# A change to a kernel

A Trainium2 kernel in Tile. Each change is traced through the code before it is run; then its result is given, and at the end why.

## The inputs

From the reference program:

~~~python
D_MODEL = 1024
BATCH = 1
SEQ = 256
DEPTH = 2
MEM_LEN = 256
ROPE_THETA = 500000.0
Q_BLOCK = 128
MLA_HEADS = 8
MLA_NOPE = 64
MLA_ROPE = 32
MLA_V = 64
MLA_Q_LORA = 384
MLA_KV_LORA = 256
DIFF_HEADS = 8
DIFF_D = 64
DIFF_ROT = DIFF_D // 4
MEM_HEADS = 4
MEM_HD = 128
N_BRANCH = 3
D_FF = 4 * D_MODEL
DEEPNORM_ALPHA = (2 * DEPTH) ** 0.25
DEEPNORM_BETA = (8 * DEPTH) ** -0.25
LN_EPS = 1e-5
MLA_OUT = MLA_HEADS * MLA_V
DIFF_QK = DIFF_HEADS * 2 * DIFF_D
DIFF_OUT = DIFF_HEADS * 2 * DIFF_D
MEM_OUT = MEM_HEADS * MEM_HD
BRANCH_W = MLA_OUT + DIFF_OUT + MEM_OUT
IN_SIZES = (MLA_Q_LORA, MLA_KV_LORA, MLA_ROPE, DIFF_QK, DIFF_QK, DIFF_OUT, MEM_OUT, N_BRANCH * D_MODEL)
N_IN = sum(IN_SIZES)
F32 = jnp.float32
PLE_DIM = 256
EPS = 1e-6
NEG = -1e30
TINY = 1e-30
SSD_W = D_MODEL
SSD_HEAD_DIM = 64
SSD_H = SSD_W // SSD_HEAD_DIM
SSD_G = 2
SSD_HG = SSD_H // SSD_G
SSD_N = 128
SSD_CONV = 5
SSD_XBC = SSD_W + 2 * SSD_G * SSD_N
SSD_CHUNK = 64
HG_W = D_MODEL
HG_HEAD_DIM = 128
def setup_inputs(seed=0):
    out = dict(first_inputs(seed))
    for name, value in second_inputs(seed + 1).items():
        if name != "x":
            out[name + "_2"] = value
    return out
def setup_inputs(seed=0):
    import zlib
    import numpy as np
    out = dict(_drawn_inputs(seed))
    spreads = {}
    factors = {'b_gate': 8.0,
     'mla_q_norm': 8.0,
     'mla_kv_norm': 8.0,
     'diff_subln': 5.19,
     'ssd_conv_b_2': 2.705,
     'ssd_d_2': 8.0,
     'ssd_norm_g_2': 4.259,
     'hg_lb_raw_2': 6.239,
     'hg_norm_g_2': 7.315,
     'ml_i_bias_2': 8.0,
     'ml_norm_g_2': 8.0,
     'norm_ffn_g_2': 3.172,
     'ffn_conv_b_2': 3.162,
     'final_norm_g_2': 2.755}
    for name, (base, spread) in spreads.items():
        noise = np.random.default_rng([zlib.crc32(name.encode()), seed]).standard_normal(out[name].shape)
        drawn = base * np.exp(spread * noise) if base else spread * noise
        out[name] = jnp.asarray(drawn.astype(out[name].dtype))
    for name, factor in factors.items():
        out[name] = (out[name] * factor).astype(out[name].dtype)
    return out
~~~

## The kernel

This version passes the check below. Parts that the changes do not touch are left out, as marked.

~~~python
import math
from contextlib import ExitStack
import numpy as np
import concourse.bass as bass
import concourse.tile as tile
from concourse import mybir
F32 = mybir.dt.float32
F32R = mybir.dt.float32r
BF16 = mybir.dt.bfloat16
I32 = mybir.dt.int32
AF = mybir.ActivationFunctionType
ALU = mybir.AluOpType
AX = mybir.AxisListType
PSUM = bass.MemoryType.PSUM
ADD, SUB, MUL, MAX, MIN = ALU.add, ALU.subtract, ALU.mult, ALU.max, ALU.min
P = 128
S = 256
D = 1024
DEPTH = 2
LN_EPS = 1e-5
EPS = 1e-6
TINY = 1e-30
ALPHA = (2 * DEPTH) ** 0.25
THETA = 500000.0
# ... lines 25 to 30 stand in the diff
C_U = 128
C_ONE = 256
C_L = 384
C_INVM = 512
C_INVD = 528
# ... lines 36 to 43 stand in the diff
    c[:, C_ID:C_ID + P] = np.eye(P)
    c[:, C_U:C_U + P] = i[:, None] <= i[None, :]
    c[:, C_ONE:C_ONE + P] = 1.0
    c[:, C_EPS] = EPS
    c[:, C_L:C_L + P] = i[:, None] >= i[None, :]
    c[:, C_INVM:C_INVM + 16] = THETA ** (-np.arange(0, 32, 2) / 32.0)
    c[:, C_INVD:C_INVD + 8] = THETA ** (-np.arange(0, 16, 2) / 16.0)
    c[:, C_HPI] = math.pi / 2
    s, t = i[:, None] % 32, np.arange(32)[None, :]
    c[:, C_MASK:C_MASK + 32] = s == t
# ... lines 54 to 60 stand in the diff
        self.parts, self.per = parts, per
    def __getitem__(self, key):
        p, k, *rest = key
        if isinstance(k, slice):
# ... lines 65 to 67 left out
            k, part = slice(a % n, (b - 1) % n + 1), self.parts[a // n]
        else:
            k, part = k % self.per, self.parts[k // self.per]
        return part[(p, k, *rest)]
class Kern:
    def __init__(self, ctx, tc, a, out, dbg=None):
# ... lines 74 to 76 left out
        self.V, self.A, self.T, self.G = nc.vector, nc.scalar, nc.tensor, nc.gpsimd
        pool = lambda n, b, **k: ctx.enter_context(tc.tile_pool(name=n, bufs=b, **k))
        self.pc = pool("const", 1)
        self.pw = pool("wgt", 2)
        self.pb = pool("big", 1)
        self.pm = pool("mid", 2)
        self.pt = pool("tiny", 4)
# ... lines 84 to 90 stand in the diff
        self.consts()
    def nm(self, n):
        self.nid += 1
        return f"{n}_{self.nid}"
    def slot(self, shape, dt=F32):
        assert int(np.prod(shape)) <= SLOT
        t = self.pb.tile([P, SLOT], dt, tag="s4", name=self.nm("s4"), bufs=self.nslot)
# ... lines 98 to 102 left out
    def tok(self, *shape):
        return Cat([self.slot((1,) + shape) for _ in range(2)], 1)
    def shape(self, t, shape):
        n = int(np.prod(shape))
        v = t[:, :n]
        if len(shape) == 2:
            v = v.rearrange("p (a b) -> p a b", a=shape[0])
# ... lines 110 to 121 stand in the diff
        return self.shape(t, shape)
    def pmm(self, shape):
        return self.psum("mm", shape, 3)
    def ptp(self, shape):
        return self.psum("tp", shape, 3)
    def ppo(self, shape):
        return self.psum("po", shape, 2)
    def dump(self, name, src):
        if name in self.dbg:
            if isinstance(src, tuple):
                for k in (0, 4):
                    self.nc.sync.dma_start(out=self.dbg[name][:, k:k + 4], in_=src[0][:, k:k + 4].bitcast(F32))
            else:
                self.nc.sync.dma_start(out=self.dbg[name], in_=src)
    def consts(self):
        nc, V = self.nc, self.V
        c = self.pc.tile([P, C_N], F32, name="cst")
        with self.tc.high_priority(20 * AHEAD):
            nc.sync.dma_start(out=c[:, :P], in_=self.a["consts"][:, :P])
        nc.sync.dma_start(out=c[:, P:], in_=self.a["consts"][:, P:])
# ... lines 142 to 155 stand in the diff
    def unit(self, parts, kt, n):
        if self.early:
            what, hl = self.early.pop(0)
            assert what == (str(parts), kt, n)
# ... lines 160 to 162 left out
        with self.tc.high_priority(AHEAD):
            for k in range(0, kt, per):
                m = min(per, kt - k)
                raw, h, l = (self.shape(self.pw.tile([P, 1024], dt, tag=tag, name=self.nm(tag), bufs=b), (m, n))
# ... lines 167 to 172 left out
                i.append(self.A.copy(out=h, in_=raw))
                i.append(self.V.tensor_tensor(out=l, in0=raw, in1=h.bitcast(F32), op=SUB))
                hs.append(h)
                ls.append(l)
        h, l = Cat(hs, per), Cat(ls, per)
        if self.fence:
            last = self.fence.pop(0)
            for n, x in enumerate(i):
# ... lines 181 to 183 left out
    def prefetch(self, parts, kt, n):
        with self.tc.high_priority(4 * AHEAD):
            self.early.append(((str(parts), kt, n), self.unit(parts, kt, n)))
    def mm(self, **k):
        return self.T.matmul(**k)
# ... lines 189 to 191 left out
        self.tc.add_manual_dep(ins.ins, after.ins.name, NOSYNC, reason="order")
    def dense_b(self, x, w, evac):
# ... lines 194 to 199 left out
        for c0 in range(0, n, step):
            cw = min(step, n - c0)
            h, l = self.unit(parts or [w[:, c0:c0 + cw]], nk, cw)
            for j in range(0, cw, 256):
# ... lines 204 to 206 left out
                for i in range(m):
                    o = j + i * P
                    for k in range(nk):
                        for q, (wt, xt) in enumerate(((h, xh), (h, xl), (l, xh))):
                            self.mm(out=ps[:tw, i], lhsT=wt[:, k, o:o + tw], rhs=xt[:, k],
                                          start=k == 0 and q == 0, stop=k == nk - 1 and q == 2)
                evac((c0 + j) // P, m, ps)
            yield
    def dense_a(self, x, cols, evac, last=False, first=False, then=None):
        xh, xl = x
        for ci, w in enumerate(cols):
# ... lines 218 to 222 left out
            tail = 2 if (last and ci == len(cols) - 1 or first and ci == 0) and len(starts) > 1 else 1
            groups = [[k0] for k0 in starts[:-tail]] + [starts[-tail:]]
            for group in groups:
                wts = [self.unit([w[k0 * P:min(nk, k0 + ku) * P]], min(ku, nk - k0), width) for k0 in group]
                if then is not None and ci == len(cols) - 1 and group[-1] == starts[-1]:
                    then()
                for tt in range(2):
                    for k0, (h, l) in zip(group, wts):
                        for k in range(k0, min(nk, k0 + ku)):
                            for q, (xt, wt) in enumerate(((xh, h), (xl, h), (xh, l))):
                                self.mm(out=pss[tt], lhsT=xt[:, k, tt * P:(tt + 1) * P], rhs=wt[:, k - k0],
# ... lines 234 to 236 left out
                yield
# ... lines 238 to 243 left out
    def mix(self, main, side, rate, rest=True):
        due, live = 0.0, True
        for _ in main:
            due += rate
            while live and due >= 1:
                due -= 1
                live = next(side, self) is not self
        if rest:
            self.run(side)
    def pipe(self, gens):
# ... lines 254 to 256 left out
        while live or more:
# ... lines 258 to 261 left out
            yield
    def weave(self, *gens):
        live = list(gens)
        while live:
            for g in list(live):
                if next(g, self) is self:
                    live.remove(g)
                else:
                    yield
    def seq(self, *gens):
        for g in gens:
            yield from g
    def split(self, xh, xl, src, scale=None):
        if scale is None:
            return (self.A.copy(out=xh, in_=src),
                    self.V.tensor_tensor(out=xl, in0=src, in1=xh.bitcast(F32), op=SUB))
        else:
            self.A.mul(out=xh, in_=src, mul=scale)
            self.V.scalar_tensor_tensor(out=xl, in0=src, scalar=scale, in1=xh.bitcast(F32), op0=MUL, op1=SUB)
    def copy(self, out, in_):
        self.evn += 1
        if self.evn % 2:
            self.V.tensor_copy(out=out, in_=in_)
        else:
            self.A.copy(out=out, in_=in_)
    def to_ch(self, block, nk, evac, tts=(0, 1), w=P):
        for tt in tts:
            for k0 in range(0, nk, 4):
                n = min(4, nk - k0)
                ps = self.ptp((n, P))
                for k in range(n):
                    self.tr(out=ps[:w, k], in_=block(tt, k0 + k), identity=self.ident)
                evac(tt, k0, n, ps[:w])
    def rsqrt(self, out, x, scale, eps, add=None):
        V = self.V
        n = x.shape[1]
        v, y, t = self.tiny((n,)), self.tiny((n,)), self.tiny((n,))
        V.tensor_scalar(out=v, in0=x, scalar1=-0.5 * scale, scalar2=-0.5 * eps if add is None else add, op0=MUL, op1=ADD)
        i = self.tiny((n,), I32)
        V.tensor_scalar(out=i, in0=v.bitcast(I32), scalar1=0x7FFFFFFF, scalar2=1, op0=ALU.bitwise_and,
                        op1=ALU.arith_shift_right)
        V.tensor_scalar(out=y.bitcast(I32), in0=i, scalar1=-1, scalar2=0x5F3759DF - 0x400000, op0=MUL, op1=ADD)
# ... lines 304 to 308 left out
            else:
                V.tensor_tensor(out=t, in0=y, in1=y, op=MUL)
                V.tensor_tensor(out=t, in0=t, in1=v, op=MUL)
                V.scalar_tensor_tensor(out=o, in0=t, scalar=1.5, in1=y, op0=ADD, op1=MUL)
# ... lines 313 to 319 stand in the diff
            self.nc.sync.dma_start(out=r[o:o + n], in_=v.rearrange("(n p) -> n p", p=P))
            offs.append((o, n))
            o += n
        ps = self.ptp((P,))
        self.tr(out=ps[:, :rows], in_=r[:rows], identity=self.ident[:rows, :rows])
        c = self.pc.tile([P, P], F32, tag="pcol" + tag, name=self.nm("pcol"), bufs=2)
        self.V.tensor_copy(out=c[:, :rows], in_=ps[:, :rows])
        return [c[:, o:o + n] for o, n in offs]
    def row_bc(self, vec):
        t = self.slot((D,))
        self.nc.sync.dma_start(out=t, in_=vec.rearrange("(o n) -> o n", o=1).broadcast_to([P, D]))
        return t
    def rope_tables(self):
        nc, V, A = self.nc, self.V, self.A
        n = 24
        pi = self.tiny((2,), I32)
        nc.sync.dma_start(out=pi, in_=self.a["positions"].rearrange("b (t p) -> p (b t)", p=P), allow_slow_non_contiguous=True)
        pf = self.tiny((2,))
        V.tensor_copy(out=pf, in_=pi)
        ang, k, r = (self.s2((2, n)) for _ in range(3))
        for tt in range(2):
            V.tensor_scalar(out=ang[:, tt], in0=self.c[:, C_INVM:C_INVM + n], scalar1=pf[:, tt:tt + 1], scalar2=None, op0=MUL)
        mg = 1.5 * 2.0 ** 23
        V.tensor_scalar(out=k, in0=ang, scalar1=1.0 / (2 * math.pi), scalar2=mg, op0=MUL, op1=ADD)
        V.tensor_scalar(out=k, in0=k, scalar1=mg, scalar2=None, op0=SUB)
        c1, c2 = 6.28125, 0.0019350051879882812
        c3 = 2 * math.pi - c1 - c2
        for q, cc in enumerate((c1, c2, c3)):
            V.scalar_tensor_tensor(out=r, in0=k, scalar=-cc, in1=ang if q == 0 else r, op0=MUL, op1=ADD)
        lim = 3.1415925
        V.tensor_scalar(out=r, in0=r, scalar1=lim, scalar2=-lim, op0=MIN, op1=MAX)
        sn, cs = self.s2((2, n)), self.s2((2, n))
        A.activation(out=sn, in_=r, func=AF.Sin)
        A.activation(out=r, in_=r, func=AF.Abs)
        A.activation(out=cs, in_=r, func=AF.Sin, scale=-1.0, bias=self.c[:, C_HPI:C_HPI + 1])
        self.rope = {}
        for half, o in ((16, 0), (8, 16)):
            t = self.pc.tile([P, 2, 2, 2, half], F32, name=f"rope{half}")
# ... lines 358 to 361 left out
    def rotate(self, x, tt, half):
        V = self.V
# ... lines 364 to 368 left out
        V.tensor_tensor(out=tf, in0=xr, in1=c.rearrange("p a b -> p (a b)").unsqueeze(1).to_broadcast([P, g, 2 * half]), op=MUL)
        for i in range(2):
            V.tensor_tensor(out=u[:, :, i], in0=x[:, :, (1 - i) * half:(2 - i) * half],
                            in1=s[:, i].unsqueeze(1).to_broadcast([P, g, half]), op=MUL)
        V.tensor_tensor(out=xr, in0=tf, in1=u.rearrange("p g a b -> p g (a b)"), op=ADD)
    def exps(self, sc, scale):
        m = sc.shape[1]
        mx, sm, r = self.tiny((m,)), self.tiny((m,)), self.tiny((m,))
        self.V.reduce_max(out=mx, in_=sc, axis=AX.X)
        self.V.tensor_scalar(out=mx, in0=mx, scalar1=-scale, scalar2=None, op0=MUL)
        e = self.s2((m, S))
        for i in range(m):
            self.A.activation(out=e[:, i], in_=sc[:, i], func=AF.Exp, bias=mx[:, i:i + 1], scale=scale,
                              accum_out=sm[:, i:i + 1])
        self.V.reciprocal(out=r, in_=sm)
        return e, r
    def pt_of(self, e):
        ps = self.ptp((2, S))
        for qt in range(2):
            for kt in range(2):
                self.tr(out=ps[:, kt, qt * P:(qt + 1) * P], in_=e[:, qt, kt * P:(kt + 1) * P], identity=self.ident)
        pT = self.s2((2, S))
        self.copy(pT, ps)
        return pT
    def scores(self, *pairs):
        scs = [self.ptp((2, S)) for _ in pairs]
        for qt in range(2):
            for sc, (q, k) in zip(scs, pairs):
                self.mm(out=sc[:, qt], lhsT=q[:, qt * P:(qt + 1) * P], rhs=k, start=True, stop=True)
        return scs
    def values(self, po, pT, v):
        for qt in range(2):
            for kt in range(2):
                self.mm(out=po[qt], lhsT=pT[:, kt, qt * P:(qt + 1) * P], rhs=v[kt], start=kt == 0, stop=kt == 1)
    def mem_kv(self, l):
# ... lines 404 to 407 left out
        return (self.dense_b(self.memT, w[:, :512], lambda j, m, ps: self.copy(kT[:, j:j + m], ps)),
                self.dense_a(self.memT, self.chunks(w[:, 512:]), lambda ci, tt, ps: self.copy(v[:, tt], ps), first=True))
    def load_ch(self, src, nk=8):
        t = self.tok(nk * P)
        for tt in range(2):
            self.nc.sync.dma_start(out=t[:, tt], in_=src[tt * P:(tt + 1) * P])
# ... lines 414 to 416 left out
    def splitter(self, x, ends=None):
        def evac(tt, k0, n, ps):
            hh, ll = (t[:, k0:k0 + n, tt * P:(tt + 1) * P] for t in x)
            i = self.split(hh, ll, ps)
            if ends is not None:
                ends.append(i)
        return evac
    def affine(self, xT, g, b, ends):
        def evac(tt, k0, n, ps):
            t = self.s2((n, P))
            hh, ll = (q[:, k0:k0 + n, tt * P:(tt + 1) * P] for q in xT)
            for k in range(n):
                c = slice(k0 + k, k0 + k + 1)
# ... lines 430 to 437 left out
        V, A = self.V, self.A
# ... lines 439 to 450 left out
        for tt in range(2):
# ... lines 452 to 455 left out
        V = self.V
        mv, rs = self.tiny((2,)), self.tiny((1,))
        V.bn_aggr(out=mv, in_=st[tt])
# ... lines 459 to 463 left out
    def first_layer(self, l, x, xT, last, filler):
        nc, V, A, T, a = self.nc, self.V, self.A, self.T, self.a
# ... lines 466 to 470 left out
        V.tensor_scalar(out=bg, in0=bg, scalar1=0.5, scalar2=None, op0=MUL)
        V.tensor_scalar(out=sub, in0=sub, scalar1=1.0 - lam0, scalar2=None, op0=MUL)
# ... lines 473 to 478 left out
        A.activation(out=lr, in_=lr, func=AF.Exp)
        nlam = self.pc.tile([P, 1], F32, tag="nlam", name=self.nm("nlam"), bufs=2)
        V.tensor_tensor(out=nlam, in0=lr[:, 1:2], in1=lr[:, 0:1], op=SUB)
        V.tensor_scalar(out=nlam, in0=nlam, scalar1=-lam0, scalar2=None, op0=ADD)
# ... lines 483 to 516 left out
        c0, cols = 640, []
# ... lines 518 to 535 left out
        for tt in range(2):
# ... lines 537 to 545 left out
        def plain(heads, q, k, v, width, scale, out):
            po = [self.ppo((heads, width)) for _ in range(2)]
# ... lines 548 to 560 left out
        def diff():
            po = [None]
# ... lines 563 to 580 left out
        def diff_norm():
            for qt in range(2):
                ms, rd = self.tiny((8,)), self.tiny((8,))
# ... lines 584 to 636 left out
        rows = [self.row_bc(a[n][l]) for n in ("ln1_g", "ln1_b")]
# ... lines 638 to 644 left out
        self.layernorm(r, st, x1, x1T, (g1, b1), rows)
# ... lines 646 to 663 left out
        r2, st = self.tok(D), stats()
# ... lines 665 to 667 left out
        rows = [self.row_bc(a[n][l]) for n in ("ln2_g", "ln2_b")]
        x2 = self.tok(D)
        if last:
            ms = self.s2((2, 2), tag="ms", bufs=2)
            def rest(tt):
                self.last_norm(r2, st, x2, rows, ms, tt)
# ... lines 674 to 676 left out
        self.layernorm(r2, st, x2, x2T, (g2, b2), rows)
        for tt in range(2):
# ... lines 679 to 681 left out
        V = self.V
# ... lines 683 to 690 left out
    def rms_ch(self, h, ms, g, rest=None, split=True):
        V, A = self.V, self.A
        uT = self.pair(8)
        ends = []
        with self.tc.high_priority(3 * AHEAD):
            hn = self.tok(D) if g is not None else h
            evac = self.affine(uT, g, None, ends) if g is not None else self.splitter(uT, ends)
            block = lambda tt, k: hn[:, tt, k * P:(k + 1) * P]
            for tt in range(2):
                if rest is not None:
                    rest(tt)
                if g is not None:
                    c0, rs = self.tiny((1,)), self.tiny((1,))
                    V.tensor_scalar(out=c0, in0=ms[:, tt, 0:1], scalar1=-0.5 / D, scalar2=-0.5 * EPS, op0=MUL, op1=ADD)
                    self.rsqrt(rs, ms[:, tt, 1:2], 1.0 / D, None, c0)
                    for c in (slice(0, 512), slice(512, D)):
# ... lines 707 to 714 left out
        self.A.activation(out=self.s2((512,)), in_=h[:, tt, ci * 512:(ci + 1) * 512], func=AF.Square,
                          accum_out=ms[:, tt, ci:ci + 1])
    def conv(self, y, ps, taps, bias):
        V, A = self.V, self.A
# ... lines 719 to 721 left out
        for i in range(m):
            A.activation(out=y[:, i], in_=ps[:, i], func=AF.Identity, scale=w[i][c], bias=bias(i))
# ... lines 724 to 732 left out
    def silu2(self, out, x, t=None):
        if t is None:
            t = self.s2(x.shape[1:])
        self.A.activation(out=t, in_=x, func=AF.Tanh, scale=0.5)
        self.V.scalar_tensor_tensor(out=out, in0=t, scalar=1.0, in1=x, op0=ADD, op1=MUL)
    def rows(self, src, add=None):
        T = self.T
        ps = self.ptp((S,))
        for d, w, tri, t0 in ((0, self.UW, self.U, 0), (32, self.LW, self.L, 1)):
            o = ps[d:d + 32]
            t1 = 1 - t0
            self.mm(out=o, lhsT=src[:, t0, d:d + 32], rhs=w, start=True, stop=False)
            if add is not None:
                for t in range(2):
                    self.mm(out=o[:, t * P:(t + 1) * P], lhsT=add[:, t, d:d + 32], rhs=self.ident, start=False, stop=False)
            self.mm(out=o[:, t1 * P:(t1 + 1) * P], lhsT=src[:, t1, d:d + 32], rhs=tri, start=False, stop=True)
        r = self.s2((S,), tag="rows", bufs=2)
        self.V.tensor_copy(out=r[:64], in_=ps[:64])
        return r
    def rows_tok(self, r):
# ... lines 753 to 782 stand in the diff
        flat = lambda v: v.rearrange("a b -> (a b)")
        nmix, cw, cbias, sng, hng, mng, nffn = self.params(
            [a["norm_mix_g_2"][l], flat(a["ssd_conv_w_2"][l]), a["ssd_conv_b_2"][l], a["ssd_norm_g_2"][l],
             a["hg_norm_g_2"][l], a["ml_norm_g_2"][l], a["norm_ffn_g_2"][l]], "a")
        fw = a["ffn_conv_w_2"][l]
        cols = [fw[0], fw[1]] + ([flat(a["hg_lb_raw_2"][i]) for i in range(DEPTH)] if l else [])
        f0, f1, *lbr = self.params(cols, "b")
        f2, fb = self.params([fw[2], a["ffn_conv_b_2"][l]], "c")
        sb = self.pc.tile([P, 96], F32, tag="sbias", name=self.nm("sbias"), bufs=2)
        for o, v in ((0, flat(a["ssd_dt_bias_2"][l])), (32, flat(a["ml_f_bias_2"][l])), (48, flat(a["ml_i_bias_2"][l])),
                     (64, flat(a["ssd_a_log_2"][l]))):
            n = v.shape[0]
            nc.sync.dma_start(out=sb[:, o:o + n], in_=v.rearrange("(o n) -> o n", o=1).broadcast_to([P, n]))
        dsk = self.pc.tile([P, 8], F32, tag="dsk", name=self.nm("dsk"), bufs=2)
        dv_ = a["ssd_d_2"][l].rearrange("(k two) -> two k", two=2)
        for i in range(2):
            nc.sync.dma_start(out=dsk[i * 64:(i + 1) * 64], in_=dv_[i:i + 1].broadcast_to([64, 8]), allow_slow_non_contiguous=True)
        V.tensor_scalar(out=dsk, in0=dsk, scalar1=0.5, scalar2=None, op0=MUL)
        for g_, c_ in ((sng, 0.5), (hng, 0.25), (mng, 0.5)):
            V.tensor_scalar(out=g_, in0=g_, scalar1=c_, scalar2=None, op0=MUL)
        if l:
            lb = self.pc.tile([P, 4, 16], F32, tag="lb", name=self.nm("lb"), bufs=2)
            mx, e0, e1 = (self.tiny((16,)) for _ in range(3))
            V.tensor_tensor(out=mx, in0=lbr[0], in1=lbr[1], op=MAX)
            for e_, r_ in ((e0, lbr[0]), (e1, lbr[1])):
                V.tensor_tensor(out=e_, in0=r_, in1=mx, op=SUB)
                A.activation(out=e_, in_=e_, func=AF.Exp)
# ... lines 810 to 814 left out
            V.tensor_tensor(out=lb[:, 0], in0=e1, in1=e0, op=SUB)
# ... lines 816 to 819 left out
    def second_layer(self, l, h, ms, rest):
        nc, V, A, a = self.nc, self.V, self.A, self.a
# ... lines 822 to 824 left out
        bc = lambda v: v.unsqueeze(1).to_broadcast([P, 2, v.shape[1]])
        def hg_cols(hg):
            o = 512 * hg
            q, fr, v = self.slot((4, S)), [self.slot((4, S)) for _ in range(2)], self.slot((2, 512))
            def gen():
                yield from self.dense_a(uT, [w[:, 5664 + o:5664 + o + 512]], lambda ci, tt, ps: A.copy(out=v[:, tt], in_=ps), first=hg == 0)
                for d in range(2):
                    c = 3616 + d * D + o
# ... lines 833 to 838 stand in the diff
        self.run(self.dense_b(uT, [w[:, 10784:10816], w[:, 2560:2592]], lambda j, m, ps: self.copy(smT[:64], ps[:64, 0])))
        ps = self.ptp((2, 64))
        for tt in range(2):
            self.tr(out=ps[:, tt], in_=smT[:64, tt * P:(tt + 1) * P], identity=self.ident[:64, :64])
        sm = self.s2((2, 64), tag="sm", bufs=1)
        V.tensor_copy(out=sm, in_=ps)
        y, t0, t1, t2 = (self.s2((2, 48)) for _ in range(4))
        V.tensor_tensor(out=y[:, :, :32], in0=sm[:, :, 32:], in1=bc(sb[:, :32]), op=ADD)
        V.scalar_tensor_tensor(out=y[:, :, 32:], in0=sm[:, :, 16:32], scalar=-1.0, in1=bc(sb[:, 32:48]), op0=MUL, op1=SUB)
        A.activation(out=t0, in_=y, func=AF.Abs)
        A.activation(out=t0, in_=t0, func=AF.Exp, scale=-1.0)
        V.tensor_scalar(out=t1, in0=t0, scalar1=2.0, scalar2=None, op0=ADD)
        V.reciprocal(out=t1, in_=t1)
        V.tensor_tensor(out=t0, in0=t0, in1=t1, op=MUL)
        V.tensor_tensor(out=t1, in0=t0, in1=t0, op=MUL)
        V.tensor_scalar(out=t2, in0=t1, scalar1=1.0 / 15, scalar2=None, op0=MUL)
        for n in (13, 11, 9, 7, 5, 3):
            V.scalar_tensor_tensor(out=t2, in0=t2, scalar=1.0 / n, in1=t1, op0=ADD, op1=MUL)
        V.scalar_tensor_tensor(out=t2, in0=t2, scalar=1.0, in1=t0, op0=ADD, op1=MUL)
        V.tensor_scalar(out=y, in0=y, scalar1=0.0, scalar2=None, op0=MAX)
        V.scalar_tensor_tensor(out=y, in0=t2, scalar=2.0, in1=y, op0=MUL, op1=ADD)
        dt = self.s2((2, 32), tag="dt", bufs=1)
        V.tensor_copy(out=dt, in_=y[:, :, :32])
        ea = self.tiny((32,))
        A.activation(out=ea, in_=sb[:, 64:96], func=AF.Exp)
        pa, sf, ig = (self.s2((2, 2, 32), tag="pad", bufs=3) for _ in range(3))
        for t in (pa, sf, ig):
            V.memset(t, 0.0)
        for tt in range(2):
            dir2 = lambda v: v.rearrange("p (d n) -> p d n", d=2)
            V.tensor_tensor(out=pa[:, tt, :, :16], in0=dir2(dt[:, tt]), in1=dir2(ea), op=MUL)
# ... lines 870 to 872 left out
        pa, sf, ig = cat(pa), cat(sf), cat(ig)
        xs, bcm = self.chan(8), self.slot((4, S))
        def ev_x(j, m, ps):
            y = self.s2((m, S))
            self.conv(y, ps, lambda i: [cw[:, 12 * t + j + i:12 * t + j + i + 1] for t in range(5)],
                      lambda i: cbias[:, j + i:j + i + 1])
# ... lines 879 to 888 stand in the diff
                for s in range(2):
                    self.mm(out=ps[:, s], lhsT=bcm[:, g, s * P:(s + 1) * P], rhs=bcm[:, 2 + g], start=True, stop=True)
                c = self.slot((2, 384))
                A.mul(out=c[:, :, :S], in_=ps, mul=0.125)
                for s in range(2):
                    A.copy(out=c[:, s, S:], in_=c[:, s, s * P:(s + 1) * P])
                cb.append(c)
            yield
            def inputs(g):
                t = [self.slot((2, 8, 64)) for _ in range(2)]
                xd.append(t)
                for tt in range(2):
                    ps = self.ptp((4, P))
                    for k in range(4):
                        self.tr(out=ps[:, k], in_=xs[:, 4 * g + k, tt * P:(tt + 1) * P], identity=self.ident)
                    for d in range(2):
                        q = dt[:, tt, d * 16 + 8 * g:d * 16 + 8 * (g + 1)].unsqueeze(2).to_broadcast([P, 8, 64])
# ... lines 906 to 914 stand in the diff
                po = self.ppo((S,))
                first, last, every = slice(0, P), slice(P, S), slice(0, S)
# ... lines 917 to 923 stand in the diff
            for hp in range(8):
                if hp % 4 == 0:
                    yield from inputs(hp // 4)
                es = [weights(2 * hp)]
                yield
                if done:
                    outputs(*done.pop())
                es.append(weights(2 * hp + 1))
                yield
                done.append((hp, es))
            outputs(*done.pop())
            yield
# ... lines 936 to 939 left out
        def ssd_norm(out):
            ps = self.ptp((2, S))
            for g in range(2):
                for k in range(4):
                    sq = self.s2((S,))
                    A.activation(out=sq, in_=yT[:, 4 * g + k], func=AF.Square)
                    self.mm(out=ps[:, g], lhsT=self.ones, rhs=sq, start=k == 0, stop=k == 3)
            rb = self.s2((2, S))
            A.activation(out=rb, in_=ps, func=AF.Sqrt, scale=0.25 / 512, bias=self.c[:, C_EPS:C_EPS + 1])
            V.reciprocal(out=rb, in_=rb)
            for g in range(2):
                V.tensor_tensor(out=yT[:, 4 * g:4 * g + 4], in0=yT[:, 4 * g:4 * g + 4],
                                in1=rb[:, g:g + 1].to_broadcast([P, 4, S]), op=MUL)
                for k in range(4 * g, 4 * g + 4):
                    A.activation(out=out[0][:, k], in_=yT[:, k], func=AF.Copy, scale=sng[:, k:k + 1])
                    V.scalar_tensor_tensor(out=out[1][:, k], in0=yT[:, k], scalar=sng[:, k:k + 1],
                                           in1=out[0][:, k].bitcast(F32), op0=MUL, op1=SUB)
        def gate(b, gt):
            return self.dense_b(uT, w[:, 11840 + b * D:11840 + (b + 1) * D],
                                lambda j, m, ps: A.activation(out=gt[:, j:j + m], in_=ps, func=AF.Tanh, scale=0.5))
        def branch(b, gt, x, wb):
            yield from self.dense_b(x, wb, self.merge(merged, gt, b == 0))
        def hg_gate(hg):
            o = 512 * hg
            gg = self.slot((4, S))
            def ev_gg(j, m, ps):
                t = self.s2((m, S))
                self.silu2(t, ps)
                for i in range(m):
                    c = 4 * hg + j + i
                    A.activation(out=gg[:, j + i], in_=t[:, i], func=AF.Copy, scale=hng[:, c:c + 1])
            return gg, self.dense_b(uT, w[:, 6688 + o:6688 + o + 512], ev_gg)
        def ml_cols(hg):
# ... lines 973 to 976 left out
            def gen():
                yield from self.dense_b(uT, w[:, 7712 + o:7712 + o + 512], lambda j, m, ps: self.copy(q[:, j:j + m], ps))
                yield from self.dense_b(uT, w[:, 8736 + o:8736 + o + 512],
                                        lambda j, m, ps: A.mul(out=k[:, j:j + m], in_=ps, mul=128 ** -0.5))
                yield from self.dense_a(uT, [w[:, 9760 + o:9760 + o + 512]],
                                        lambda ci, tt, ps: self.copy(va[:, tt, :, :P], ps.rearrange("p (a b) -> p a b", b=P)))
            return (q, k, va), gen()
        def ml_gate(hg):
            o = 512 * hg
            mo = self.slot((4, S))
            def ev_o(j, m, ps):
                t = self.s2((m, S))
                A.activation(out=t, in_=ps, func=AF.Tanh, scale=0.5)
                for i in range(m):
                    c = 4 * hg + j + i
                    A.activation(out=mo[:, j + i], in_=t[:, i], func=AF.Identity, scale=mng[:, c:c + 1], bias=mng[:, c:c + 1])
            return mo, self.dense_b(uT, w[:, 10816 + o:10816 + o + 512], ev_o)
        def ml_rows():
            ra = self.rows(sf, ig)
            rm = self.s2((S,), tag="rows", bufs=2)
            V.tensor_tensor_scan(out=rm[:32], data0=ra[:32], data1=ra[:32], initial=-3.0e38, op0=MAX, op1=MAX)
            V.tensor_copy(out=rm[32:64], in_=ra[32:64])
            for n in range(8):
# ... lines 1000 to 1013 stand in the diff
                hd = 4 * hg + i
# ... lines 1015 to 1029 stand in the diff
                    den = self.tiny((2,))
                    A.activation(out=den, in_=ps[:, :, 128], func=AF.Abs)
                    V.tensor_tensor(out=den, in0=den, in1=em[:, tt, :, hd], op=MAX)
                    V.reciprocal(out=den, in_=den)
                    o = hs[:, tt, i]
                    A.activation(out=o, in_=ps[:, 0, :P], func=AF.Copy, scale=den[:, 0:1])
                    V.scalar_tensor_tensor(out=o, in0=ps[:, 1, :P], scalar=den[:, 1:2], in1=o, op0=MUL, op1=ADD,
                                           accum_out=sums[:, 0, tt, i:i + 1])
            yield from self.pipe([head(i) for i in range(4)])
            out = out()
            V.tensor_scalar(out=sums[:, 0], in0=sums[:, 0], scalar1=-1.0 / P, scalar2=None, op0=MUL)
            for tt in range(2):
                junk = self.s2((P,))
                for i in range(4):
                    A.activation(out=junk, in_=hs[:, tt, i], func=AF.Square, bias=sums[:, 0, tt, i:i + 1],
                                 accum_out=sums[:, 1, tt, i:i + 1])
                rs = self.tiny((4,))
# ... lines 1047 to 1050 left out
                ps = self.ptp((4, P))
                for i in range(4):
                    self.tr(out=ps[:, i], in_=hs[:, tt, i], identity=self.ident)
                self.gated(out, mo)(tt, 0, 4, ps)
            yield
# ... lines 1056 to 1064 stand in the diff
            def new():
                parts.append(self.pair(4))
                return parts[-1]
            return new
        whole = lambda parts: tuple(Cat([q.parts[0] for q in z], 4) for z in zip(*parts))
        side = mlstm(0, rows, *m0, mo0, half(ym))
        self.mix(self.dense_b(uT, w[:, :1024], ev_z), side, MIX[1], False)
# ... lines 1072 to 1074 left out
        self.mix(self.seq(gate(0, gt), branch(0, gt, ysT, a["w_br_ssd_2"][l])), side, MIX[1])
        h1, h1d = hg_cols(1)
        gg1, gg1d = hg_gate(1)
        self.mix(self.seq(h1d, gg1d), self.hgrn(l, 0, *h0, gg0, half(yh), lb), MIX[2])
# ... lines 1079 to 1081 left out
        self.mix(self.seq(m1d, mo1d, gate(1, gt)), self.hgrn(l, 1, *h1, gg1, half(yh), lb), MIX[3])
        yhT = whole(yh)
        self.dump(f"yh{l}", yhT)
        gt2 = self.chan(8)
        self.mix(self.seq(branch(1, gt, yhT, a["w_br_hg_2"][l]), gate(2, gt2)), mlstm(1, rows, *m1, mo1, half(ym)), MIX[4])
# ... lines 1087 to 1092 stand in the diff
        def add(h, ms):
            def ev(ci, tt, ps):
                o = h[:, tt, ci * 512:(ci + 1) * 512]
                V.tensor_tensor(out=o, in0=o, in1=ps, op=ADD)
# ... lines 1097 to 1099 left out
        pt = self.s2((2, 256))
        for tt in range(2):
            nc.sync.dma_start(out=pt[:, tt], in_=a["p_2"][l, 0, tt * P:(tt + 1) * P])
        pT = self.s2((2, S), F32R), self.s2((2, S), F32R)
        self.to_ch(lambda tt, k: pt[:, tt, k * P:(k + 1) * P], 2, self.splitter(pT))
        ms = self.s2((2, 2), tag="ms", bufs=2)
        self.run(self.dense_a(mT, self.chunks(a["w_out_2"][l]), add(h, ms), True))
        for tt in range(2):
            self.dump(f"mix{l}_{tt}", h[:, tt])
        pp = self.tok(D)
# ... lines 1110 to 1115 left out
        for j in range(0, F, 2):
# ... lines 1117 to 1119 left out
            for o in (0, F):
# ... lines 1121 to 1124 left out
                ys.append(y)
# ... lines 1126 to 1131 left out
        def ev_p(ci, tt, ps):
            t = self.s2((512,))
            c = slice(ci * 512, (ci + 1) * 512)
            A.activation(out=t, in_=ps, func=AF.Tanh, scale=0.5)
# ... lines 1136 to 1138 left out
        ms = self.s2((2, 2), tag="ms", bufs=2)
        self.run(self.dense_a(hT, self.chunks(a["w_ple_gate_2"][l]), ev_p, True, True,
                              then=(lambda: self.first_unit(l + 1)) if l < DEPTH - 1 else None))
        for tt in range(2):
# ... lines 1143 to 1152 left out
    def hgrn(self, l, hg, q, f, v, gg, yT, lb):
        V, A, T = self.V, self.A, self.T
        k, Q = [self.slot((4, S)) for _ in range(2)], [self.slot((4, S)), q]
        for d in range(2):
            A.activation(out=k[d], in_=f[d], func=AF.Sigmoid, scale=-1.0)
        for d in range(2):
            A.activation(out=f[d], in_=f[d], func=AF.Tanh, scale=0.5)
# ... lines 1160 to 1170 left out
        yield
# ... lines 1172 to 1177 left out
        def prod(o, lh, rh):
            self.mm(out=o, lhsT=lh, rhs=rh, start=True, stop=True)
        mask = lambda m: m.unsqueeze(1).to_broadcast([P, 8, 32])
        flat = lambda t: t.rearrange("p a b c -> p (a b) c")
        ps = self.ptp((4, 2, 32))
        blocks(ps, lambda o, i, c, b: prod(o, ks[i // 2][:, i % 2, c:c + 32], q[:, i, c:c + 32]), 32)
        V.tensor_tensor(out=flat(ac), in0=flat(ps), in1=mask(self.masks[0]), op=MUL)
        for d in range(2):
            V.tensor_tensor(out=Q[d], in0=q, in1=f[d], op=MUL)
        yield
        tp = f
        for n in range(8):
            L = 1 << n
            if L <= 16:
                ps = self.ptp((4, 2, 32))
                def small(o, i, c, b):
                    o = o.rearrange("p (n two l) -> p n two l", two=2, l=L)
                    for d in range(2):
                        qb = Q[d][:, i, c:c + 32].rearrange("p (n two l) -> p n two l", two=2, l=L)
# ... lines 1197 to 1199 left out
                if L == 16:
# ... lines 1201 to 1240 left out
        for tt in range(2):
            po = self.ppo((4, P))
# ... lines 1243 to 1258 left out
        V = self.V
        g = self.row_bc(self.a["final_norm_g_2"])
        for tt in range(2):
# ... lines 1262 to 1283 left out
        for tt in range(2):
# ... lines 1285 to 1291 left out
        for tt in range(2):
# ... lines 1293 to 1323 left out
~~~

## The check

Each version is built for the chip and then run in the instruction-level simulator with its race detector on. The run must end, and the outputs must be finite and agree with the reference within bounds. A version can fail by a data race, a semaphore race, a deadlock, NaN or inf, wrong values, a read of memory that it has not written, or a refusal by the build. The simulator fills memory that was never written with NaN and refuses most reads of bytes that still belong to an earlier tile. Tile gives a tile its slot at its first write; tiles of one tag take their slots in the order in which the code first writes them, while other ready work may be reordered; a deadlock over slots is found when the kernel is built.

## Change 1, to the kernel above

~~~diff
--- before.py
+++ after.py
@@ -25,6 +25,7 @@
 BIG = 1e30
 SLOT = 1040
 AHEAD = 100
+DEC = 4
 MIX = (1.5, 0.5, 1.1, 1.2, 1.3)
 NOSYNC = mybir.DependencyInfo(mybir.DependencyClass.NoSync, mybir.DependencyReason.DATA)
 C_ID = 0
@@ -36,8 +37,7 @@
 C_HPI = 536
 C_EPS = 537
 C_MASK = 538
-C_E = C_MASK + 6 * 32
-C_N = C_E + 64
+C_N = C_MASK + 6 * 32
 def const_array():
     c = np.zeros((P, C_N), np.float32)
     i = np.arange(P)
@@ -54,7 +54,6 @@
     for n, w in enumerate((1, 2, 4, 8, 16)):
         m = (s // (2 * w) == t // (2 * w)) & (s // w != t // w)
         c[:, C_MASK + 32 * (n + 1):C_MASK + 32 * (n + 2)] = m
-    c[:, C_E:C_E + 64] = (i[:, None] % 64) == np.arange(64)[None, :]
     return c
 class Cat:
     def __init__(self, parts, per):
@@ -84,7 +83,9 @@
         self.nslot = 24
         self.fence = []
         self.early = []
+        self.spare, self.turn = True, 0
         self.par = {}
+        self.pd = pool("rowd", 1, space=bass.MemoryType.DRAM)
         self.ps = pool("ps", 4, space=PSUM)
         self.evn = 0
         self.nid = 0
@@ -110,12 +111,16 @@
         elif len(shape) == 3:
             v = v.rearrange("p (a b c) -> p a b c", a=shape[0], b=shape[1])
         return v
-    def s2(self, shape, dt=F32, bufs=10, tag="s2"):
+    def s2(self, shape, dt=F32, bufs=7, tag="s2"):
+        if tag == "s2" and self.spare:
+            self.turn += 1
+            if self.turn * DEC // 12 != (self.turn - 1) * DEC // 12:
+                return self.shape(self.pm.tile([P, 768], dt, tag="dec", name=self.nm(tag), bufs=DEC), shape)
         n = 512 if tag == "s2" else int(np.prod(shape))
         t = self.pm.tile([P, n], dt, tag=tag, name=self.nm(tag), bufs=bufs)
         return self.shape(t, shape)
     def tiny(self, shape, dt=F32):
-        t = self.pt.tile([P, 32], dt, tag="tiny", name=self.nm("tiny"), bufs=40)
+        t = self.pt.tile([P, 32], dt, tag="tiny", name=self.nm("tiny"), bufs=32)
         return self.shape(t, shape)
     def psum(self, tag, shape, bufs):
         t = self.ps.tile([P, 512], F32, tag=tag, name=self.nm(tag), bufs=bufs)
@@ -142,14 +147,9 @@
         self.c = c
         self.ident = c[:, C_ID:C_ID + P]
         self.U, self.L = c[:, C_U:C_U + P], c[:, C_L:C_L + P]
-        self.E = self.pc.tile([P, 64], F32R, name="E")
-        V.tensor_copy(out=self.E, in_=c[:, C_E:C_E + 64])
-        self.identb = self.pc.tile([P, P], BF16, name="identb")
-        V.tensor_copy(out=self.identb, in_=self.ident)
-        self.inv_u = self.pc.tile([P, P], BF16, name="inv_u")
-        V.tensor_scalar(out=self.inv_u, in0=self.U, scalar1=-BIG, scalar2=BIG, op0=MUL, op1=ADD)
-        self.inv_l = self.pc.tile([P, P], BF16, name="inv_l")
-        V.tensor_scalar(out=self.inv_l, in0=self.L, scalar1=-BIG, scalar2=BIG, op0=MUL, op1=ADD)
+        self.bar = self.pc.tile([P, 3, P], BF16, name="bar")
+        for n, tri in enumerate((self.U, self.L, self.U)):
+            self.G.tensor_scalar(out=self.bar[:, n], in0=tri, scalar1=-BIG, scalar2=BIG, op0=MUL, op1=ADD)
         self.ones = c[:, C_ONE:C_ONE + P]
         self.UW, self.LW = c[:, C_U:C_U + S], c[:, C_ONE:C_ONE + S]
         self.masks = [c[:, C_MASK + 32 * n:C_MASK + 32 * (n + 1)] for n in range(6)]
@@ -313,7 +313,7 @@
     def params(self, vecs, tag):
         rows = sum(int(np.prod(v.shape)) // P for v in vecs)
         assert rows <= P
-        r = self.pc.tile([P, P], F32, tag="prow", name=self.nm("prow"), bufs=2)
+        r = self.pc.tile([P, P], F32, tag="prow", name=self.nm("prow"), bufs=1)
         o, offs = 0, []
         for v in vecs:
             n = int(np.prod(v.shape)) // P
@@ -753,30 +753,26 @@
         ps = self.ptp((2, 64))
         for tt in range(2):
             self.tr(out=ps[:, tt], in_=r[:64, tt * P:(tt + 1) * P], identity=self.ident[:64, :64])
-        t = self.s2((2, 64), tag="rtok", bufs=3)
+        t = self.s2((2, 64), tag="rtok", bufs=4)
         self.V.tensor_copy(out=t, in_=ps)
         return t
-    def rows_hl(self, r):
-        R = self.s2((S,), F32R, tag="R", bufs=1)
-        self.A.copy(out=R[:64], in_=r[:64])
-        self.V.tensor_tensor(out=R[64:], in0=r[:64], in1=R[:64].bitcast(F32), op=SUB)
-        return R
-    def decay(self, R, h, tok):
-        out = []
-        for s in range(2):
-            ps = self.ptp((384,))
-            full, part = ((h, self.inv_u), (32 + h, self.inv_l))
-            if s:
-                full, part = part, full
-            cols = slice(s * P, (s + 1) * P)
-            for o, (r, inv), tok_cols, diag in ((ps[:, :S], full, slice(0, S), cols), (ps[:, S:], part, cols, slice(0, P))):
-                self.mm(out=o, lhsT=self.E[:, r:r + 1].to_broadcast([P, P]), rhs=R[:, tok_cols], start=True, stop=False)
-                self.mm(out=o[:, diag], lhsT=self.identb, rhs=inv, start=False, stop=True)
-            e = self.s2((384,))
-            for o, r in ((slice(0, S), full[0]), (slice(S, 384), part[0])):
-                self.A.activation(out=e[:, o], in_=ps[:, o], func=AF.Exp, scale=-1.0, bias=tok[:, s, r:r + 1])
-            out.append(e)
-        return out
+    def rows_out(self, r, heads, tag):
+        d = self.pd.tile([heads, 2, 384], F32, tag=tag, name=self.nm(tag), bufs=2)
+        f, b = r[:heads], r[32:32 + heads]
+        for s, c, src in ((0, slice(0, S), f), (0, slice(S, 384), b[:, :P]), (1, slice(0, S), b), (1, slice(S, 384), f[:, P:])):
+            self.nc.gpsimd.dma_start(out=d[:, s, c], in_=src)
+        return d
+    def decay(self, rd, h, tok):
+        e = self.s2((2, 384), tag="dec", bufs=DEC)
+        with self.tc.high_priority(AHEAD):
+            self.nc.gpsimd.dma_start(out=e, in_=rd[h:h + 1].broadcast_to([P, 2, 384]))
+            b = e.rearrange("p s (n t) -> p s n t", t=P)
+            self.G.tensor_tensor(out=b[:, 0, 0:3:2], in0=b[:, 0, 0:3:2], in1=self.bar[:, 0:2], op=ADD)
+            self.G.tensor_tensor(out=b[:, 1, 1:3], in0=b[:, 1, 1:3], in1=self.bar[:, 1:3], op=ADD)
+        for s, r in ((0, (h, 32 + h)), (1, (32 + h, h))):
+            for o, q in ((slice(0, S), r[0]), (slice(S, 384), r[1])):
+                self.A.activation(out=e[:, s, o], in_=e[:, s, o], func=AF.Exp, scale=-1.0, bias=tok[:, s, q:q + 1])
+        return e
     def second_params(self, l):
         nc, V, A, a = self.nc, self.V, self.A, self.a
         lb = None
@@ -833,6 +829,7 @@
                     yield from self.dense_b(uT, w[:, c:c + 512], lambda j, m, ps: A.copy(out=fr[d][:, j:j + m], in_=ps))
                 yield from self.dense_b(uT, w[:, 2592 + o:2592 + o + 512], lambda j, m, ps: self.silu2(q[:, j:j + m], ps))
             return (q, fr, v), gen()
+        self.spare = False
         h0, h0d = hg_cols(0)
         next(h0d)
         smT = self.s2((S,), tag="rows", bufs=2)
@@ -879,10 +876,12 @@
             self.silu2(xs[:, j:j + m] if j < 8 else bcm[:, j - 8:j - 8 + m], y)
         xbc = self.dense_b(uT, w[:, 1024:2560], ev_x)
         yT = xs
+        def ssd_rows():
+            r = self.rows(pa)
+            srows.extend((self.rows_tok(r), self.rows_out(r, 16, "rds")))
+            yield
         def ssd():
-            r = self.rows(pa)
-            tok = self.rows_tok(r)
-            R = self.rows_hl(r)
+            tok, rd = srows
             cb, xd = [], []
             for g in range(2):
                 ps = self.ptp((2, S))
@@ -906,9 +905,8 @@
                         V.tensor_tensor(out=t[d][:, tt], in0=ps.rearrange("p n (a b) -> p (n a) b", b=64), in1=q, op=MUL)
                 yield
             def weights(hd):
-                e = self.decay(R, hd, tok)
-                for s in range(2):
-                    V.tensor_tensor(out=e[s], in0=e[s], in1=cb[hd // 8][:, s], op=MUL)
+                e = self.decay(rd, hd, tok)
+                V.tensor_tensor(out=e, in0=e, in1=cb[hd // 8], op=MUL)
                 return e
             def outputs(hp, es):
                 xf, xb = xd[hp // 4]
@@ -917,7 +915,7 @@
                 for n, (x, s, o, e) in enumerate(((xf, 0, every, every), (xb, 0, first, slice(S, 384)),
                                                   (xf, 1, last, slice(S, 384)), (xb, 1, every, every))):
                     for i in range(2):
-                        self.mm(out=po[64 * i:64 * i + 64, o], lhsT=x[:, s, 2 * hp % 8 + i], rhs=es[i][s][:, e],
+                        self.mm(out=po[64 * i:64 * i + 64, o], lhsT=x[:, s, 2 * hp % 8 + i], rhs=es[i][:, s, e],
                                 start=n == 0, stop=n == 3)
                 V.scalar_tensor_tensor(out=yT[:, hp], in0=xs[:, hp], scalar=dsk[:, hp:hp + 1], in1=po, op0=MUL, op1=ADD)
             done = []
@@ -1000,14 +998,15 @@
                 d = 1 << n
                 V.tensor_tensor(out=rm[32:64, :S - d], in0=rm[32:64, :S - d], in1=rm[32:64, d:], op=MAX)
             atok, mtok = self.rows_tok(ra), self.rows_tok(rm)
-            R = self.rows_hl(rm)
-            em = self.s2((2, 64), tag="rtok", bufs=3)
+            rd = self.rows_out(rm, 8, "rdm")
+            em = self.s2((2, 64), tag="rtok", bufs=4)
             V.tensor_tensor(out=em, in0=atok, in1=ig, op=SUB)
             V.tensor_tensor(out=em, in0=em, in1=mtok, op=SUB)
             A.activation(out=em, in_=em, func=AF.Exp)
-            return R, atok, em.rearrange("p t (d n) -> p t d n", d=2)
+            rows.extend((rd, atok, em.rearrange("p t (d n) -> p t d n", d=2)))
+            yield
         def mlstm(hg, rows, q, k, va, mo, out):
-            R, atok, em = rows
+            rd, atok, em = rows
             hs = self.slot((2, 4, P))
             sums = self.s2((2, 2, 4), tag="sums", bufs=2)
             def head(i):
@@ -1015,15 +1014,15 @@
                 sp = self.ptp((2, S))
                 for s in range(2):
                     self.mm(out=sp[:, s], lhsT=k[:, i, s * P:(s + 1) * P], rhs=q[:, i], start=True, stop=True)
-                e = self.decay(R, hd, atok)
+                e = self.decay(rd, hd, atok)
+                V.tensor_tensor(out=e[:, :, :S], in0=e[:, :, :S], in1=sp, op=MUL)
                 for s in range(2):
-                    V.tensor_tensor(out=e[s][:, :S], in0=e[s][:, :S], in1=sp[:, s], op=MUL)
-                    V.tensor_tensor(out=e[s][:, S:], in0=e[s][:, S:], in1=sp[:, s, s * P:(s + 1) * P], op=MUL)
+                    V.tensor_tensor(out=e[:, s, S:], in0=e[:, s, S:], in1=sp[:, s, s * P:(s + 1) * P], op=MUL)
                 yield
                 for tt in range(2):
                     ps = self.ppo((2, 129))
-                    f = [(e[0][:, tt * P:(tt + 1) * P], 0)] + ([(e[1][:, S:], 1)] if tt else [])
-                    b = [(e[1][:, tt * P:(tt + 1) * P], 1)] + ([] if tt else [(e[0][:, S:], 0)])
+                    f = [(e[:, 0, tt * P:(tt + 1) * P], 0)] + ([(e[:, 1, S:], 1)] if tt else [])
+                    b = [(e[:, 1, tt * P:(tt + 1) * P], 1)] + ([] if tt else [(e[:, 0, S:], 0)])
                     for d, ops in enumerate((f, b)):
                         for n, (lh, s) in enumerate(ops):
                             self.mm(out=ps[:, d], lhsT=lh, rhs=va[:, s, i, :129], start=n == 0, stop=n == len(ops) - 1)
@@ -1056,9 +1055,10 @@
         m0, m0d = ml_cols(0)
         gg0, gg0d = hg_gate(0)
         mo0, mo0d = ml_gate(0)
+        srows, rows = [], []
+        h0d = self.seq(ssd_rows(), h0d)
         self.mix(xbc, h0d, 1, False)
-        self.mix(self.seq(h0d, m0d, mo0d, gg0d), ssd(), MIX[0])
-        rows = ml_rows()
+        self.mix(self.seq(h0d, ml_rows(), m0d, mo0d, gg0d), ssd(), MIX[0])
         ysT = self.pair(8)
         ym, yh = [], []
         def half(parts):
@@ -1087,6 +1087,7 @@
         ymT = whole(ym)
         self.dump(f"ym{l}", ymT)
         self.run(branch(2, gt2, ymT, a["w_br_ml_2"][l]))
+        self.spare = True
         mT = self.pair(8)
         for k in range(0, 8, 2):
             self.split(mT[0][:, k:k + 2], mT[1][:, k:k + 2], merged[:, k:k + 2], 0.5)
~~~

### Trace

1. The diff in order.
- `DEC = 4` is new. `C_E` and its 64 columns leave the constants, so `C_N` is 538 + 192 = 730.
- `self.spare`, `self.turn` and a DRAM pool `rowd` are new.
- `s2` falls from 10 to 7 buffers. With `spare` set, some calls go to tag `dec`, [P, 768], 4 buffers. `tiny` falls from 40 to 32.
- `E`, `identb`, `inv_u` and `inv_l` give way to `bar`, [P, 3, P] in BF16, written on GpSimd.
- `prow` has 1 buffer and `rtok` has 4.
- `rows_hl` gives way to `rows_out`, four DMAs into DRAM. `decay` becomes a broadcast DMA, two GpSimd adds and four activations.
- `spare` is False from `hg_cols(0)` to the end of the third branch.
- `ssd_rows` and `ml_rows` become generators that fill `srows` and `rows`.
- `weights`, `outputs` and `mlstm` index one [P, 2, 384] tile in place of two tiles.

2. Constants. The masks occupy 538 to 729, so the last mask ends at `C_N`. The printed users of `C_E` and `E` are all removed. `const_array` and the tile `cst` both use `C_N`, so the sizes agree.

3. `bar`. `-BIG * tri + BIG` gives 0 where the triangle is 1 and 1e30 elsewhere, finite in BF16. GpSimd reads and writes SBUF only. Are the blocks the right ones? The old `decay` for s = 0 added `inv_u` on columns 0:128 and `inv_l` on 256:384. The new `b[:, 0, 0:3:2]` is blocks 0 and 2, paired with `bar[:, 0:2]` = U, L. For s = 1 the old one added `inv_l` on 128:256 and `inv_u` on 256:384. The new `b[:, 1, 1:3]` takes `bar[:, 1:3]` = L, U. Both operands have shape [P, 2, 128], and the pairing matches.

4. Row contents. The old matmul for s = 0 put row h over all 256 tokens, then row 32+h over tokens 0:128. For s = 1 it put row 32+h over all, then row h over 128:256. `rows_out` writes f, `b[:, :P]`, b, `f[:, P:]` into the same four places, 256 + 128 = 384 columns each, so every byte of `d` is written. With 16 heads it reads r[0:16] and r[32:48], both inside the `r[:64]` copy. With 8 heads it reads rm[0:8] and rm[32:40], which the scan and the copy write. Head indices end at 15 and 7, inside `d`. The bias index q is h or 32+h as before.

5. Could a broadcast read overtake the four DRAM writes? The Trainium skill's page "DMA: Bandwidth & Descriptors" states that two DMAs on one queue are unordered and that a dependent one must wait for the full completion count. Here `d` is a tile of a Tile pool in DRAM, and both sides access that tile, so the RAW dependency is recorded and a semaphore wait is generated. `rd[h:h+1]` overlaps all four writers. The tags `rds` and `rdm` each get one tile per layer, so nothing is overwritten. A source may repeat under a broadcast. The destination names each element once, and its partitions are dim 0.

6. GpSimd neighbours. The DMA lands in `e`, then the two adds run in place on disjoint blocks, then ScalarE reads `e`. Every core adds on its own 16 partitions, and neither add reads across partitions. The DMA-to-add and add-to-activation edges are tile dependencies. After Exp, masked positions hold exp(-1e30 + tok) = 0. The plain positions carry the FP32 row directly, where the old path rebuilt it from high and low parts. The values therefore remain the same or improve.

7. Consumers. In `weights`, `e` and `cb` are both (2, 384). In `outputs`, `es[i][:, s, e]` selects the old `es[i][s][:, e]`. In `mlstm`, `sp` is (2, 256) in PSUM and `e[:, :, :S]` has the same shape, with one PSUM input on VectorE. The four lhsT slices translate index for index. Each is 128 wide.

8. Does `ssd` unpack `srows` before it is filled? `h0d = self.seq(ssd_rows(), h0d)` evaluates the old generator as its argument. On the first yield of `xbc`, due = 1, and `next(side)` runs `ssd_rows`, which extends `srows` by two. Even without it, the next mix begins with `h0d` as its main part before `ssd()` starts. `pa` is already concatenated. For `mlstm`, `rows` receives three entries when `ml_rows` runs in the main part, which `mix` exhausts. The unpack occurs at the first `next(side)` of the later mix. `second_layer` binds both lists before any generator runs.

9. `rtok` and `rows` buffers. `tok` stays live through `ssd`, while `ml_rows` now runs beside it and makes `atok`, `mtok` and `em`. That is 4 tiles in 4 slots, and the next layer reuses them after they die. Tag `rows`: `smT`, `r`, `ra`, `rm` with 2 slots. `smT` and `r` have finite readers, already in the code before `ra` and `rm`, so no cycle forms.

10. `dec` slots. In `ssd` at hp = 1, `done` holds 2 tiles, `weights(2)` makes a third, `outputs` frees two, and `weights(3)` follows. The peak is 3 of 4, and the same at hp = 7. `ssd` completes inside its mix before `mlstm` starts. A head in `mlstm` holds one tile where it formerly held two of `s2`. The depth of `pipe` is left out.

11. `s2` with 7 buffers. While `spare` is False, no decay tile uses it. Formerly the three live heads took 6 of 10, so 7 leave more for the others than the 4 they had. While `spare` is True, turn 1 and 2 give 0, turn 3 gives 1, so every third call takes `dec`. Ten consecutive live tiles split at most 7 and 3 or 6 and 4, which fits 7 + 4. `pT` after `spare = True` is two consecutive calls, so at most one sits in `dec`. F32R and F32 have equal widths.

12. `s4` slots around `ssd`. uT 4, h 2, xs 2, bcm 1, h0 4, cb 2, xd 4, m0 3, gg0 1, mo0 1 make 24, equal to `nslot`. Does moving one `h0d` step matter? The whole set fits at once, so the order within it cannot create a cycle. `hs` and `ysT` come after `cb` and `xd` die.

13. `prow` with one buffer: its transpose is issued before the next `params` writes, so the next call only waits. `tiny` with 32 closes on the printed users: the held ones number a few per stage (three in `exps`, about four in `rsqrt`). Some users are left out.

14. Space. Added: `dec` 12288, `rtok` 512, `bar` 768, together 13568 bytes. Removed: `s2` 6144, `tiny` 1024, R 1024, `prow` 512, the four constants 1024, `C_E` 256, together 9984. The net growth is 3584 bytes per partition. The weight pool's buffers are left out, so no total can be formed.

15. Forecast. No printed line gives a fault. The riskiest new access is the broadcast read of `rd`, closed by `d` being a pool tile that writers and readers share. The remaining doubt is the unseen space total and unseen holders of `s2` and `tiny`. The version is expected to pass.

Verdict before the run: it passes the check (chance of passing: 77 in 100).

### Result

The version passed the check. It also gave the right result on a Trainium2 chip.

## Why change 1 passed

A near version read memory that it had not written, or went out of bounds:

~~~text
RuntimeError: Attempt to read data for sbuf tensor s4_2050_11153 (id: 1708) accessed memory that's potentially conflicting with
  - s4_1767_9396 (line 98, 
~~~

From that version to this one:

~~~diff
--- before.py
+++ after.py
@@ -1057,5 +1057,6 @@
         mo0, mo0d = ml_gate(0)
         srows, rows = [], []
-        self.mix(xbc, self.seq(ssd_rows(), h0d), 1, False)
+        h0d = self.seq(ssd_rows(), h0d)
+        self.mix(xbc, h0d, 1, False)
         self.mix(self.seq(h0d, ml_rows(), m0d, mo0d, gg0d), ssd(), MIX[0])
         ysT = self.pair(8)
~~~

The most fragile place is a Python generator. `self.mix(xbc, h0d, 1, False)` passes `rest` as False, so `mix` leaves `side` suspended, and the next line resumes `h0d`. In the near version the side was an unnamed `self.seq(ssd_rows(), h0d)`. `seq` runs `yield from g`. When `mix` returned, nothing held that wrapper. Python closes a dropped suspended generator and passes the close on to the generator it is delegating to, here the old `h0d`. The next `mix` then found `h0d` finished, so whatever work of `hg_cols(0)` remained at that point was never emitted.

The later code still reads `q`, `fr` or `v` through `*h0`. Those come from `self.slot`, tag `s4`, and the part of a tile that is never written gets no fresh bytes. The message fits: an `s4` tile is read whose memory conflicts with the earlier `s4_1767_9396`. That the partly unwritten tile is one of these is likely, since the message does not name the pair by role.

`h0d = self.seq(ssd_rows(), h0d)` keeps the wrapper alive, and the second `mix` continues that same object. The deciding rule is Python's generator rule, applied to the printed code, and the message supports it.

The trace in hindsight. The forecast was right. Step 8 came nearest: it followed `srows` and `rows` to their readers and quoted the rebinding, but checked only the order of filling. It never asked what becomes of a suspended side generator when `mix` returns with `rest` False, which is what that line protects. One sentence of step 8 is false as written: `second_layer` does not bind both lists before any generator runs, because `next(h0d)` has already advanced one before `srows, rows = [], []`. What holds, and is all the argument needs, is that the lists are bound before `ssd_rows`, `ml_rows`, `ssd` or `mlstm` runs. The sum in step 14, 13568 less 9984 giving 3584 bytes, recounts. The run settles the open space total and the unseen holders of `s2` and `tiny`. Steps 10, 11, 12 and 13 rested partly on left-out lines: the depth of `pipe`, other holders of `s2`, the sizes of `pair` and `ml_cols`, and some `tiny` users.

To carry over. When a change wraps a half-run generator in another and hands it to a driver that may stop early, check that the code which resumes the work holds the wrapper itself, because dropping it closes the inner generator and its remaining writes are never emitted.
